# A change to a kernel

A Trainium2 kernel in raw Bass. Each change is traced through the code before it is run; then its result is given, and at the end why.

## The inputs

From the reference program:

~~~python
D_MODEL = 1024
BATCH = 1
SEQ = 256
DEPTH = 2
N_CONV_LAYERS = DEPTH // 2
N_ATTN_LAYERS = DEPTH - N_CONV_LAYERS
N_HEADS = 8
HEAD_DIM = D_MODEL // (2 * N_HEADS)
V_HEAD_DIM = 2 * HEAD_DIM
CONV_WIDTH = 31
FFN_CONV_WIDTH = 3
D_FF = ((8 * D_MODEL // 3 + 255) // 256) * 256
N_BUCKETS = 32
MAX_DISTANCE = 128
MAX_EXACT = N_BUCKETS // 2
Q_BLOCK = 128
EPS = 1e-6
N_MIXERS = 2
CHUNK = 64
RMS_EPS = 1e-6
RWKV_HEAD = 64
RWKV_HEADS = D_MODEL // RWKV_HEAD
DECAY_LORA = max(32, int(round(1.8 * D_MODEL ** 0.5 / 32)) * 32)
A_LORA = max(32, int(round(1.8 * D_MODEL ** 0.5 / 32)) * 32)
GATE_LORA = max(32, int(round(0.6 * D_MODEL ** 0.8 / 32)) * 32)
GN_EPS = 64e-5
N_SHIFT_MIX = 6
SGU_BLOCK = 128
D_SGU = D_MODEL
SGU_GROUPS = 8
SGU_GROUP_DIM = D_SGU // SGU_GROUPS
LN_EPS = 1e-5
D_FF_2 = -(-8 * D_MODEL // (3 * 256)) * 256
N_A = (DEPTH + 1) // N_MIXERS + (0 if N_MIXERS == 2 else 0)
N_B = DEPTH // N_MIXERS
_drawn_inputs = setup_inputs
def setup_inputs(seed=0):
    out = dict(first_inputs(seed))
    for name, value in second_inputs(seed + 1).items():
        if name != "x":
            out[name + "_2"] = value
    return out
def setup_inputs(seed=0):
    import zlib
    import numpy as np
    out = dict(_drawn_inputs(seed))
    spreads = {}
    factors = {'cm_b1': 2.966, 'rwkv_gn_b_2': 3.584, 'sgu_b_in_2': 4.847, 'sgu_ln_b_2': 8.0}
    for name, (base, spread) in spreads.items():
        noise = np.random.default_rng([zlib.crc32(name.encode()), seed]).standard_normal(out[name].shape)
        drawn = base * np.exp(spread * noise) if base else spread * noise
        out[name] = __import__('jax').numpy.asarray(drawn.astype(out[name].dtype))
    for name, factor in factors.items():
        out[name] = (out[name] * factor).astype(out[name].dtype)
    return out
~~~

## The kernel

This version passes the check below. Parts that the changes do not touch are left out, as marked.

~~~python
from contextlib import ExitStack
import math
import numpy as np
import concourse.bass as bass
from concourse import mybir
F32 = mybir.dt.float32
F32R = mybir.dt.float32r
ALU = mybir.AluOpType
ACT = mybir.ActivationFunctionType
AX_X = mybir.AxisListType.X
ds = bass.ds
P = 128
D = 1024
T = 256
DC = D // P
DFF = 2816
FC = DFF // P
# ... lines 18 to 20 left out
HEADS = 8
# ... lines 22 to 31 left out
SLOTS = 4
LEAD = 2
KT, KT_DOWN = DC, FC // 2
# ... lines 35 to 44 left out
START, COUNT, TILES, OWN = {}, {}, {}, {}
_at, _own = 0, {KT: 0, KT_DOWN: 0}
for _n, _c, _k in PHASES:
    START[_n], COUNT[_n], TILES[_n], OWN[_n] = _at, _c, _k, _own[_k]
# ... lines 49 to 93 left out
CCOL = {}
# ... lines 95 to 119 left out
def program(nc, w8, w11, wmod, par, con, xin, relb, crow, lora_in, lora_out, sgu_ws, sgu_bs, out):
    scratch = nc.dram_tensor("rel_bias_rows", (HEADS, 384), F32, kind="Internal").ap()
    with ExitStack() as ctx:
# ... lines 123 to 134 left out
        UW = KT_DOWN * P
        raw = fixed("raw", [P, SLOTS, UW])
        hi_at = top[0]
        hi = fixed("hi", [P, SLOTS, UW], F32R)
        lo_at = top[0]
        lo = fixed("lo", [P, SLOTS, UW], F32R)
# ... lines 141 to 145 left out
        inv = fixed("inv", [P, 2, T])
# ... lines 147 to 152 left out
        small = fixed("small", [P, 32])
# ... lines 154 to 165 left out
        OH = at(2, "OH", [P, DC, T], F32R)
        OL = at(3, "OL", [P, DC, T], F32R)
# ... lines 168 to 187 left out
        O = at(4, "O", [P, HEADS, T])
# ... lines 189 to 239 left out
        PS = [ctx.enter_context(nc.psum_tensor(f"ps{n}", [P, 512], F32)) for n in range(8)]
# ... lines 241 to 248 left out
        ident, ones, heads_ones = const("ident"), const("ones"), const("heads")
        raw_landed = [S(f"raw_landed{s}") for s in range(SLOTS)]
        mod_landed = [S(f"mod_landed{s}") for s in range(SLOTS)]
        hi_made, lo_made = S("hi_made"), S("lo_made")
        mm_done, evac_done = S("mm_done"), S("evac_done")
        mod_done = S("mod_done")
        par_landed, con_landed, x_landed = S("par_landed"), S("con_landed"), S("x_landed")
        operand_ready = S("operand_ready")
        ready_at, n = {}, 0
# ... lines 258 to 272 left out
        def wait(eng, sem, value):
            if isinstance(value, int) and value <= 0:
                return
            eng.wait_ge(sem, value)
        def bodies(eng, name, body, peel_first=False, peel_last=False, peel_all=False):
            n = COUNT[name] // SLOTS
            if peel_all:
                for i in range(n):
                    body(i, i == n - 1)
                return
            a, b = int(peel_first), n - int(peel_last)
            for i in range(min(a, n)):
                body(i, i == n - 1)
            if b - a > 1:
                with eng.Fori(a, b) as i:
                    body(i, False)
            elif b - a == 1:
                body(a, a == n - 1)
            if b < n and b >= a:
                body(b, True)
        def next_tiles(name):
            k = NAMES.index(name) + 1
            return TILES[NAMES[k]] if k < len(NAMES) else None
# ... lines 296 to 309 left out
        def _(sp):
            sp.dma_start(cond[:], crow.to_broadcast([P, D])).then_inc(S("c_landed"), 16)
            def load_mod(m, s):
                wait(sp, mod_done, slot_free(m, s) if isinstance(m, int) else m - 1)
                sp.dma_start(modraw[:, s], wmod[ds(m, 1)].rearrange("a p n -> p (a n)")).then_inc(mod_landed[s], 16)
            def load_unit(name, i, r):
                kt = TILES[name]
                src = w8 if kt == KT else w11
                wait(sp, lo_made, START[name] - 3 + r + 4 * i)
# ... lines 319 to 323 left out
            def distance_biases():
                sp.wait_ge(S("bias_rows"), 1)
                sp.dma_start(scratch, xt[0:HEADS].rearrange("p a t -> p (a t)")[:, 0:384]).then_inc(S("rows_stored"), 16)
                sp.wait_ge(S("rows_stored"), 16)
                sp.wait_ge(mod_done, 96)
                skewed = bass.AP(tensor=scratch.tensor, offset=0, ap=[[1, P], [384, HEADS], [1, T]])
                sp.dma_start(biasrev[:], skewed).then_inc(S("bias_landed"), 16)
            def lora_weights():
                sp.wait_ge(evac_done, START["rw_k"])
                sp.dma_start(l1[:], lora_in.rearrange("p (c n) -> p c n", c=DC)).then_inc(S("lora_landed"), 16)
                sp.dma_start(l2[:], lora_out.rearrange("p (c n) -> p c n", c=3)).then_inc(S("lora_landed"), 16)
            def gating_weights():
                sp.wait_ge(evac_done, START["sgu_v"])
                sp.dma_start(wsr[:], sgu_ws.rearrange("p (g j) -> p g j", g=DC)).then_inc(S("sgu_landed"), 16)
                sp.dma_start(bsb[:].rearrange("p g i -> p (g i)"), sgu_bs.to_broadcast([P, D])
                             ).then_inc(S("sgu_landed"), 16)
            after_four = {"att_q": distance_biases, "rw_k": lora_weights,
                          "sgu_v": gating_weights}
            sp.dma_start(X[:], xin.rearrange("p (c t) -> p c t", c=DC)).then_inc(x_landed, 16)
            for m in range(MOD_START):
                load_mod(m, m % SLOTS)
# ... lines 345 to 350 left out
            def body(name, i):
                for r in range(SLOTS):
                    if r >= LEAD or name != "conv_up" or not isinstance(i, int) or i:
                        load_unit(name, i, r)
                    if r == SLOTS - 1:
                        rides = name, i, 0
                    elif isinstance(i, int) and i == 0:
                        before = NAMES[max(NAMES.index(name) - 1, 0)]
                        rides = before, COUNT[before] // SLOTS - 1, r + 1
                    else:
                        rides = name, i - 1, r + 1
                    if rides[0] != name or r == SLOTS - 1 or not isinstance(i, int) or i:
                        load_riders(*rides)
            for name in NAMES:
                if name == "conv_down":
                    sp.dma_start(con_sb[:, EARLY:NCONST], con[:, EARLY:NCONST]).then_inc(S("rest_landed"), 16)
                    sp.dma_start(small[0:32, 16:24], relb).then_inc(S("rest_landed"), 16)
                if name in after_four:
                    body(name, 0)
                    after_four[name]()
                    body(name, 1)
                else:
                    bodies(sp, name, lambda i, last: body(name, i), peel_first=True,
# ... lines 374 to 379 left out
        def _(pe):
            def keep_busy(n, bank, width=T):
                for _ in range(n):
                    pe.matmul(PS[bank][:, 0:width], ones, con_sb[:, 0:width], start=True, stop=True)
            def early_taps(c, q):
                pe.wait_ge(S("diags_made"), c + 1)
                pe.wait_ge(evac_done, 2 * c + 2)
                wait(pe, S("cv_ready"), c - 1)
                for j in range(PE_TAPS):
                    ins = pe.matmul(PS[5 + 2 * q][:, 0:T], diags[:, q, j],
                                    upad[:].rearrange("p c t -> p (c t)")[:, ds((PAD + T) * c + j, T)],
                                    start=(j == 0), stop=(j == PE_TAPS - 1))
                ins.then_inc(S("taps_done"), 1)
# ... lines 393 to 403 stand in the diff
                        pe.wait_ge(lo_made, u + 1)
                        if not (fresh and isinstance(i, int) and i == 0):
                            wait(pe, evac_done, u - 3)
                        elif r == 0:
                            pe.wait_ge(evac_done, start)
                        for k in range(kt):
                            if r == 0 or (down and r == 1):
                                pe.wait_ge(S("hidden_split") if down else operand_ready, ready_at[name] + k0 + k + 1)
                            w = slice(k * P, (k + 1) * P)
                            first = k == 0 and (not down or r % 2 == 0)
                            final = k == kt - 1 and (not down or r % 2 == 1)
                            pe.matmul(bank[:, 0:T], lo[:, r, w], oh[:, k0 + k], start=first, stop=False)
                            pe.matmul(bank[:, 0:T], hi[:, r, w], ol[:, k0 + k], start=False, stop=False)
                            ins = pe.matmul(bank[:, 0:T], hi[:, r, w], oh[:, k0 + k], start=False, stop=final)
                            if after_chunk and isinstance(i, int) and i == 0 and r == 0:
                                after_chunk(k)
                            if beside and isinstance(i, int) and i == 0 and r == 0 and k < kt - 1:
                                keep_busy(1, 7, beside)
# ... lines 422 to 428 stand in the diff
                        keep_busy(1, 7)
                    pe.wait_ge(ready, base + c + 1)
                    ins = pe.matmul(STAT[:, columns:columns + T], ones, src[:, c], start=(c == 0), stop=(c == DC - 1))
                ins.then_inc(done, 1)
            def norm(n):
                sum_chunks(S("xsq_ready"), DC * n, SQ, T, S("xstat_done"))
            def first_layer(name, n):
                def stat(k):
                    pe.wait_ge(S("xsq_ready"), DC * n + k + 1)
                    return pe.matmul(STAT[:, T:2 * T], ones, Y[:, k], start=(k == 0), stop=(k == DC - 1))
                def after_chunk(k):
                    if k >= 2:
                        stat(k - 2)
                def between(i, r):
# ... lines 443 to 451 stand in the diff
                pe.matmul(STAT[:, 0:T], ones, SQ[:, DC - 1], start=False, stop=True).then_inc(S("ystat_done"), 1)
                keep_busy(then, 7)
            pe.wait_ge(con_landed, 16)
            norm(0)
            pe.wait_ge(mod_done, 11)
            keep_busy(14, 7)
            layer("conv_up", OH, OL, between_conv_units)
            keep_busy(5, 6)
# ... lines 460 to 464 left out
            keep_busy(2, 0)
            for c in range(DC):
                pe.wait_ge(S("cvsq_ready"), c + 1)
                ins = pe.matmul(PS[6][:, 0:T], ones, SQ[:, c], start=(c == 0), stop=(c == DC - 1))
            ins.then_inc(S("cv_var"), 1)
            keep_busy(9, 0)
            out_layer("conv_down", OH, OL, 0, 0)
            pe.wait_ge(S("rest_landed"), 32)
            pe.matmul(PS[6][0:HEADS, 0:384], small[0:32, 16:24], con_sb[0:32, CCOL["bucket"]:CCOL["bucket"] + 384],
                      start=True, stop=True).then_inc(S("rows_done"), 1)
# ... lines 475 to 481 stand in the diff
            def transposes(count, src, banks, copied, done):
                for g in range(count):
                    wait(pe, copied, g - len(banks) + 1)
                    for q in range(4):
                        ins = pe.transpose(PS[banks[g % len(banks)]][:, q * P:(q + 1) * P], src(g, q), ident)
                    ins.then_inc(done, 1)
            pe.wait_ge(evac_done, START["att_k"])
# ... lines 489 to 491 left out
            pe.wait_ge(evac_done, START["att_out"])
            pe.wait_ge(S("vt_copied"), 4)
            pe.matmul(PS[5][:, 0:2], ones, small[:, 2:4], start=True, stop=True).then_inc(S("lam_sum"), 1)
            NA = 2 * HEADS
            def scores(n):
                h, qb = n // 2, n % 2
                nk = P * (qb + 1)
                wait(pe, S("att_scaled"), n - 1)
                for c in range(2):
                    rows = slice(HEAD_DIM * c, HEAD_DIM * (c + 1))
# ... lines 502 to 505 left out
            for n in range(NA + 2):
                if n + 1 < NA:
                    scores(n + 1)
                if 1 <= n <= NA:
# ... lines 510 to 513 left out
                    wait(pe, S("aT_copied"), m - 1)
                    for kb in range(m % 2 + 1):
                        ins = pe.transpose(PS[4 + m % 2][:, kb * P:(kb + 1) * P], aa[:, m % 2, kb * P:(kb + 1) * P], ident)
                    ins.then_inc(S("aT_done"), 1)
                if n >= 2:
                    m = n - 2
                    pe.wait_ge(S("aT_copied"), m + 1)
                    wait(pe, S("o_copied"), m - 1)
# ... lines 522 to 524 left out
                    ins.then_inc(S("pv_done"), 1)
            for c in range(HEADS):
                pe.wait_ge(S("osq_ready"), c + 1)
                w = CCOL["whole_row"] + 7 - c
                ins = pe.matmul(PS[0][0:HEADS, 0:T], con_sb[:, w:w + HEADS], SQ[:, c], start=(c == 0), stop=(c == HEADS - 1))
            ins.then_inc(S("ostat_done"), 1)
            keep_busy(4, 7)
            pe.wait_ge(S("oinv_ready"), 1)
            for c in range(HEADS):
                wait(pe, S("o_normed"), c - 2)
                pe.matmul(PS[1 + c % 3][:, 0:T], ident[0:HEADS, c:c + 1].to_broadcast([HEADS, P]), inv[0:HEADS, 0],
                          start=True, stop=True).then_inc(S("o_spread"), 1)
# ... lines 537 to 543 stand in the diff
            def half_sums(dst, src, c):
                w = CCOL["half_row"] + 14 - 2 * c
                return pe.matmul(dst, con_sb[:, w:w + RH], src, start=(c == 0), stop=(c == DC - 1))
            def spread_halves(dst, head_rows, rows, c):
                return pe.matmul(dst, head_rows[:, c * P:(c + 1) * P], rows, start=True, stop=True)
            def kk_sum(c):
                pe.wait_ge(S("kksq_ready"), c + 1)
                half_sums(PS[4][0:RH, 0:T], (root, inv)[c % 2][:, 0], c).then_inc(S("kk_summed"), 1)
# ... lines 552 to 558 stand in the diff
                for j in range(2):
                    pe.wait_ge(S("xs_ready"), DC * j + k + 1)
                    ins = pe.matmul(PS[j][LORA * j:LORA * (j + 1), 0:T], l1[:, k, LORA * j:LORA * (j + 1)], xs[j][:, k],
                                    start=(k == 0), stop=(k == DC - 1))
                    if k == DC - 1:
                        ins.then_inc(S("lora1_done"), 1)
            kk_sum(DC - 1)
            pe.wait_ge(evac_done, START["rw_r"])
# ... lines 567 to 572 left out
            for j in range(3 * DC):
                bank = PS[5 + j % 3]
                wait(pe, S("lora2_used"), j - 2)
                if j < 2 * DC:
                    c, b = j // 2, j % 2
                    rows = slice(LORA * b, LORA * (b + 1))
                    pe.wait_ge(S("lora1_used"), b + 1)
                    ins = pe.matmul(bank[:, 0:T], l2[rows, 0, c * P:(c + 1) * P], root[rows, 0], start=True, stop=True)
                else:
# ... lines 582 to 584 left out
                    ins = pe.matmul(bank[:, 0:T], l2[:, 2, c * P:(c + 1) * P], inv[:, 0], start=False, stop=True)
                ins.then_inc(S("lora2_done"), 1)
            def kk_spreads(i, r):
# ... lines 588 to 592 left out
                for c in range(3 * k, min(3 * k + 3, DC)):
                    wait(pe, S("kk_ready"), c - 2)
                    spread_halves(PS[5 + c % 3][:, 0:T], head_rows_k, inv[0:RH, 1], c).then_inc(S("kk_spread"), 1)
            layer("rw_r", RH2, RL2, kk_spreads, peel_first=True)
# ... lines 597 to 614 left out
            layer("rw_v", OH, OL, second_products, peel_first=True)
            pe.wait_ge(evac_done, START["rw_out"])
# ... lines 617 to 621 left out
            for g in range(8):
                wait(pe, S("rwt_copied"), g - 3)
                for q in range(4):
                    ins = pe.transpose(PS[g % 4][:, q * P:(q + 1) * P], rw_src(g, q), ident)
                ins.then_inc(S("rwt_done"), 1)
            def gram(tb, bs, banks):
                for q in range(4):
                    for b, p in zip(bs, banks):
                        rows, tok, c = rows_of(b), slice(tb * P, (tb + 1) * P), 4 * (b // 2) + q
                        pe.matmul(PS[p + q // 2][:, (q % 2) * T:(q % 2 + 1) * T], Kt_[rows, c, tok],
                                  AR[rows, c, tb].rearrange("p a t -> p (a t)"), start=True, stop=True)
                    for b, p in zip(bs, banks):
                        rows, tok, c = rows_of(b), slice(tb * P, (tb + 1) * P), 4 * (b // 2) + q
# ... lines 635 to 644 left out
            def first_t(tb):
                pe.wait_ge(S("level_by_act"), tb + 1)
                pe.wait_ge(S("level_by_dve"), tb + 1)
                for n in range(RH * tb, RH * (tb + 1)):
                    to = slice((n % RH) * BLK, (n % RH + 1) * BLK)
# ... lines 650 to 669 left out
            def z_part(k):
                tb, g = PAIRS[k]
                pe.wait_ge(S("apb_made"), 2 * k + 2)
                wait(pe, S("yc_copied"), k)
# ... lines 674 to 772 left out
            for c in range(DC):
                wait(pe, S("gn_scaled"), c - 2)
                spread_halves(PS[5 + c % 3][:, 0:T], head_rows_y, inv[0:RH, 0], c).then_inc(S("gn_spread"), 1)
# ... lines 776 to 781 left out
            def gate_sums(i, r):
                if 4 * i + r == 0:
                    pe.wait_ge(evac_done, START["sgu_u"])
# ... lines 785 to 801 left out
            for g in range(DC):
                wait(pe, S("sgu_used"), g - 1)
# ... lines 804 to 810 left out
        def _(act):
            def weights_hi(name, i, r, kt):
                u = START[name] + 4 * i + r + LEAD
                s = (r + LEAD) % SLOTS
                act.wait_ge(raw_landed[s], 16 * (START[name] // 4 + (r + LEAD) // SLOTS + 1) + 16 * i)
                wait(act, mm_done, u - 3)
                act.activation(hi[:, s, 0:kt * P], raw[:, s, 0:kt * P], ACT.Copy).then_inc(hi_made, 1)
            def layer(name, evacuate, peel_first=False, hold=False):
                start, kt, nxt = START[name], TILES[name], next_tiles(name)
                def body(i, last):
                    for r in range(SLOTS):
                        if not (last and r >= LEAD):
                            weights_hi(name, i, r, kt)
                        elif nxt and not hold:
                            weights_hi(name, i, r, nxt)
                        evacuate(i, r, start + 4 * i + r)
                bodies(act, name, body, peel_first=peel_first or start == 0, peel_last=(nxt != kt or start == 0))
            def copy_out(dst, func=ACT.Copy, b=None):
                def evacuate(i, r, u):
                    act.wait_ge(mm_done, u + 1)
# ... lines 831 to 836 left out
                    ins.then_inc(evac_done, 1)
                return evacuate
            flatY, flatSQ = (x[:].rearrange("p c t -> p (c t)") for x in (Y, SQ))
            def with_square(n, down, gain, biased=False):
# ... lines 841 to 843 left out
                def evacuate(i, r, u):
                    if down and r % 2 == 0:
                        return
                    act.wait_ge(mm_done, u + 1)
                    c = 2 * i + r // 2 if down else 4 * i + r
                    src = PS[r - 1 if down else r][:, 0:T]
                    if biased:
                        act.activation(flatSQ[:, ds(T * c, T)], src, ACT.Square, bias=par_sb[:, ds(COL["cm_b2"] + c, 1)]
                                       ).then_inc(S("ysq_ready"), 1)
                        act.activation(flatY[:, ds(T * c, T)], src, ACT.Identity, scale=gain(c), bias=bgain[:, ds(c, 1)]
                                       ).then_inc(evac_done, 1)
                    else:
                        act.activation(flatSQ[:, ds(T * c, T)], src, ACT.Square).then_inc(S("ysq_ready"), 1)
                        act.activation(flatY[:, ds(T * c, T)], src, ACT.Copy, scale=gain(c)
                                       ).then_inc(evac_done, 2 if down else 1)
# ... lines 859 to 866 left out
            def scaled_hi(n, gain):
                for c in range(0, DC, 2):
                    wait_x(act, n - 1, c)
                    for k in (c, c + 1):
                        act.activation(OH[:, k], X[:, k], ACT.Copy, scale=gain(k)).then_inc(S("oh_ready"), 1)
# ... lines 872 to 895 left out
            def conv_ffn_up(name, l):
                def evacuate(i, r, u):
# ... lines 898 to 901 left out
                    act.wait_ge(mm_done, u + 1)
                    wait(act, S("prod_made"), pair - 1)
                    act.activation(tmp[:, kind, q], PS[r][:, 0:T], ACT.Identity, scale=flatpar[:, ds(w, 1)],
                                   bias=flatpar[:, ds(b, 1)]).then_inc(S("tap2_made"), 1)
                    if kind == 1:
                        act.wait_ge(evac_done, u)
# ... lines 908 to 926 left out
            def diagonals(c, q):
                wait(act, S("taps_done"), c - 1)
# ... lines 929 to 933 left out
            for s in range(LEAD):
                act.wait_ge(raw_landed[s], 16)
                act.activation(hi[:, s, 0:KT * P], raw[:, s, 0:KT * P], ACT.Copy).then_inc(hi_made, 1)
            norm(0, [(OH, 0, 0)])
            def conv_up(i, r, u):
                if r % 2:
                    act.wait_ge(mm_done, u + 1)
                    c = 2 * i + r // 2
                    wait(act, evac_done, START["conv_up"] + 4 * i + r - 3)
# ... lines 943 to 952 left out
            for c in range(DC):
# ... lines 954 to 956 left out
                act.activation(OH[:, c], Y[:, c], ACT.Copy).then_inc(S("oh_ready"), 1)
# ... lines 958 to 976 left out
            act.wait_ge(evac_done, START["att_q"])
            layer("att_q", copy_out(Q))
            act.wait_ge(S("lam_sum"), 1)
            act.activation(small[:, 4:6], PS[5][:, 0:2], ACT.Exp).then_inc(S("lam_exp"), 1)
            NA = 2 * HEADS
            for n in range(NA + 2):
                if n < NA:
                    nk, s = P * (n % 2 + 1), n % 2
                    act.wait_ge(S("att_negmax"), n + 1)
                    wait(act, S("att_probs"), n - 1)
                    for c in range(2):
                        act.activation(pr[:, s, c, 0:nk], ss[:, s, c, 0:nk], ACT.Exp, scale=-1.0,
                                       bias=small[:, 8 + 2 * s + c:9 + 2 * s + c],
                                       accum_out=small[:, 12 + 2 * s + c:13 + 2 * s + c]).then_inc(S("att_exp"), 1)
                if 1 <= n <= NA:
# ... lines 992 to 994 left out
                    wait(act, S("pv_done"), m - 1)
                    act.activation(aT[:, m % 2, 0:nk], PS[4 + m % 2][:, 0:nk], ACT.Copy).then_inc(S("aT_copied"), 1)
                if n >= 2:
# ... lines 998 to 1001 left out
                    if m % 2:
                        act.wait_ge(S("o_copied"), m + 1)
                        act.activation(SQ[:, m // 2], O[:, m // 2], ACT.Square).then_inc(S("osq_ready"), 1)
            take_root(root[0:HEADS, 0], PS[0][0:HEADS, 0:T], 1 / P, eps[0:HEADS], S("ostat_done"), 1, S("oroot_ready"))
            for c in range(DC):
                act.wait_ge(S("o_normed"), c + 1)
                act.activation(OH[:, c], O[:, c], ACT.Copy).then_inc(S("oh_ready"), 1)
# ... lines 1009 to 1020 left out
            def keys_out(i, r, u):
                k = 4 * i + r
                act.wait_ge(mm_done, u + 1)
                wait(act, S("kk_summed"), k - 1)
                act.activation((root, inv)[k % 2][:, 0], PS[r][:, 0:T], ACT.Square, scale=col("k_k", k)
                               ).then_inc(S("kksq_ready"), 1)
                act.activation(K_[:, k], PS[r][:, 0:T], ACT.Copy).then_inc(evac_done, 1)
# ... lines 1028 to 1040 left out
            act.activation(inv[:, 0], PS[3][:, 0:T], ACT.Sigmoid).then_inc(S("lora1_used"), 1)
            for j in range(3 * DC):
                act.wait_ge(S("lora2_done"), j + 1)
                src = PS[5 + j % 3][:, 0:T]
                if j == 2 * DC:
                    act.activation(inv[0:RH, 1], PS[4][0:RH, 0:T], ACT.Sqrt).then_inc(S("kkroot_ready"), 1)
# ... lines 1047 to 1131 left out
            for c in range(DC):
                act.wait_ge(S("yg_ready"), c + 1)
                act.activation(OH[:, c], Yc[:, c], ACT.Copy).then_inc(S("oh_ready"), 1)
# ... lines 1135 to 1141 left out
            def gelu_out(dst, first, k):
                act.wait_ge(S("gelu_input"), first + k + 1)
                act.activation(dst[:, k], tmp[:, k % 4, 0], ACT.Gelu, bias=col("sgu_b_in", (DC if dst is Vs_ else 0) + k)
                               ).then_inc(evac_done, 1)
# ... lines 1146 to 1171 left out
            for c in range(DC):
                act.wait_ge(S("us_ready"), c + 1)
                act.activation(OH[:, c], Us_[:, c], ACT.Copy).then_inc(S("oh_ready"), 1)
# ... lines 1175 to 1181 left out
        def _(dve):
            chain = Chain(dve, S("dve_chain"))
            stt = dve.scalar_tensor_tensor
            def weights_lo(name, i, r, kt):
# ... lines 1186 to 1188 left out
                dve.tensor_tensor(lo[:, s, 0:kt * P], raw[:, s, 0:kt * P], hi[:, s, 0:kt * P].bitcast(F32), ALU.subtract
                                  ).then_inc(lo_made, 1)
# ... lines 1191 to 1194 left out
            def layer(name, evacuate=None, peel_all=False, peel_first=False, hold=False):
                start, kt, nxt = START[name], TILES[name], next_tiles(name)
                def body(i, last):
                    for r in range(SLOTS):
                        if not (last and r >= LEAD):
                            weights_lo(name, i, r, kt)
                        elif nxt and not hold:
                            weights_lo(name, i, r, nxt)
                        if evacuate:
                            evacuate(i, r, start + 4 * i + r)
                        for m, s, landed in riders(name, i, r):
                            mod_unit(m, s, landed)
                if peel_all:
                    for i in range(COUNT[name] // SLOTS):
                        body(i, i == COUNT[name] // SLOTS - 1)
                else:
                    bodies(dve, name, body, peel_first=peel_first, peel_last=(nxt != kt))
# ... lines 1212 to 1214 left out
            def residual(n, next_gain=None):
                invert(inv[:, 0], root[:, 0], S("yroot_ready"), n + 1)
                pairs = DC // 2
                def scale(p):
                    dve.tensor_tensor(Y[:, 2 * p:2 * p + 2], Y[:, 2 * p:2 * p + 2],
                                      inv[:, 0].unsqueeze(1).to_broadcast([P, 2, T]), ALU.mult).then_inc(S("y_scaled"), 1)
# ... lines 1221 to 1241 left out
            def scaled_lo(c, gain):
                oh_count[0] += 1
                dve.wait_ge(S("oh_ready"), oh_count[0])
                stt(out=OL[:, c], in0=X[:, c], scalar=gain(c), in1=OH[:, c].bitcast(F32), op0=ALU.mult, op1=ALU.subtract
                    ).then_inc(operand_ready, 1)
            def late_inverse(n):
                invert(inv[:, 1], root[:, 1], S("xroot_ready"), n + 1)
            def low_part(src, h, l, c, shift=None):
# ... lines 1250 to 1256 left out
                ins.then_inc(operand_ready, 1)
# ... lines 1258 to 1298 left out
            def first_lo(s):
                dve.wait_ge(hi_made, s + 1)
                dve.tensor_tensor(lo[:, s, 0:KT * P], raw[:, s, 0:KT * P], hi[:, s, 0:KT * P].bitcast(F32), ALU.subtract
                                  ).then_inc(lo_made, 1)
# ... lines 1303 to 1314 left out
            def conv_up(i, r, u):
# ... lines 1316 to 1319 left out
                stt(out=upad[:, c, PAD:], in0=PS[r - 1][:, 0:T], scalar=col("cm_b1", c), in1=tmp[:, 0, r // 2],
                    op0=ALU.add, op1=ALU.mult).then_inc(evac_done, 2)
                dve.wait_ge(evac_done, u + 1)
# ... lines 1323 to 1360 left out
            dve.tensor_tensor(xt[0:HEADS].rearrange("p a t -> p (a t)")[:, 0:384], PS[6][0:HEADS, 0:384],
                              con_sb[0:HEADS, CCOL["future"]:CCOL["future"] + 384], ALU.add).then_inc(S("bias_rows"), 1)
            pair0 = {n: FC * k for k, n in enumerate(UP)}
            def product(q, pair, a, b):
                dve.wait_ge(S("silu_made"), pair + 1)
                wait(dve, S("hidden_split"), pair - 1)
                dve.tensor_tensor(tmp[:, 3, q], a, b, ALU.mult).then_inc(S("prod_made"), 1)
            def conv_ffn_up(name, l):
                units0 = 2 * FC * l
                def evacuate(i, r, u):
# ... lines 1371 to 1375 left out
                    stt(out=t[:, 1:], in0=PS[r][:, 0:T - 1], scalar=par_sb[:, ds(w + 2 * FC, 1)], in1=t[:, 1:],
                        op0=ALU.mult, op1=ALU.add).then_inc(S("tap1_made"), 1)
                    dve.wait_ge(S("tap1_made"), unit + 1)
                    stt(out=t[:, 2:], in0=PS[r][:, 0:T - 2], scalar=par_sb[:, ds(w, 1)], in1=t[:, 2:],
                        op0=ALU.mult, op1=ALU.add).then_inc(evac_done, 1)
                    if kind == 1:
                        dve.wait_ge(evac_done, u + 1)
                        product(q, pair0[name] + 2 * i + q, tmp[:, 2, q], tmp[:, 1, q])
                layer(name, evacuate, peel_first=(l == 0))
            def glu_up(name, n):
                def evacuate(i, r, u):
# ... lines 1387 to 1389 left out
                    if isinstance(i, int) and i == 0 and r == 1:
                        late_inverse(n)
                    pair = pair0[name] + 2 * i + q
                    dve.wait_ge(mm_done, u + 1)
                    dve.tensor_tensor(tmp[:, 0, q], PS[r - 1][:, 0:T], inv[:, 1], ALU.mult).then_inc(S("gate_scaled"), 1)
                    dve.tensor_tensor(tmp[:, 1, q], PS[r][:, 0:T], inv[:, 1], ALU.mult).then_inc(evac_done, 2)
                    dve.wait_ge(evac_done, u + 1)
                    product(q, pair, tmp[:, 2, q], tmp[:, 1, q])
                layer(name, evacuate, peel_first=True)
            conv_ffn_up("ffn0_up", 0)
# ... lines 1400 to 1406 left out
            def normed_out(dst, k):
                dve.wait_ge(mm_done, START["att_v" if dst is V else "att_k"] + k + 1)
                dve.tensor_tensor(dst[:, k], PS[k % 4][:, 0:T], inv[:, 1], ALU.mult).then_inc(evac_done, 1)
# ... lines 1410 to 1417 left out
            def queries_input(i, r, u):
                c = 4 * i + r
                normed_out(K, c)
                stt(out=HT[:, c], in0=X[:, c], scalar=ngain[:, 2, c:c + 1], in1=inv[:, 1], op0=ALU.mult, op1=ALU.mult
# ... lines 1422 to 1440 left out
            chain.link(dve.tensor_tensor(small[:, 6:7], small[:, 5:6], small[:, 4:5], ALU.subtract))
            dve.tensor_scalar(small[:, 7:8], small[:, 6:7], -LAMBDA_INIT, None, ALU.add).then_inc(S("lam_ready"), 1)
            dve.wait_ge(S("lam_ready"), 1)
            neg_lam = small[:, 7:8]
            NA = 2 * HEADS
            rs = small[:, 24:28]
            for n in range(NA + 1):
                if n < NA:
                    h, qb, s = n // 2, n % 2, n % 2
                    nk = P * (qb + 1)
                    wait(dve, S("att_exp"), 2 * n - 2)
                    dve.wait_ge(S("att_scores"), n + 1)
                    for c in range(2):
                        ins = stt(out=ss[:, s, c, 0:nk], in0=PS[2 * s + c][:, 0:nk], scalar=-HEAD_DIM ** -0.5,
# ... lines 1455 to 1457 left out
                    dve.tensor_reduce(small[:, 8 + 2 * s:10 + 2 * s], ss[:, s, :, 0:nk], AX_X, ALU.min
                                      ).then_inc(S("att_negmax"), 1)
                if n >= 1:
# ... lines 1461 to 1463 left out
                    chain.link(dve.reciprocal(rs[:, 2 * s:2 * s + 2], small[:, 12 + 2 * s:14 + 2 * s]))
                    wait(dve, S("aT_done"), m - 1)
                    chain.link(dve.tensor_scalar(aa[:, s, 0:nk], pr[:, s, 1, 0:nk], rs[:, 2 * s + 1:2 * s + 2], neg_lam,
                                                 ALU.mult, ALU.mult))
                    stt(out=aa[:, s, 0:nk], in0=pr[:, s, 0, 0:nk], scalar=rs[:, 2 * s:2 * s + 1], in1=aa[:, s, 0:nk],
                        op0=ALU.mult, op1=ALU.add).then_inc(S("att_probs"), 1)
            chain.link(dve.tensor_scalar(small[:, 0:1], col("subln_g"), 1.0 - LAMBDA_INIT, None, ALU.mult))
            dve.wait_ge(S("oroot_ready"), 1)
            dve.reciprocal(inv[0:HEADS, 0], root[0:HEADS, 0]).then_inc(S("oinv_ready"), 1)
            for c in range(DC + 2):
                if c < DC:
                    dve.wait_ge(S("o_spread"), c + 1)
                    stt(out=O[:, c], in0=O[:, c], scalar=small[:, 0:1], in1=PS[1 + c % 3][:, 0:T], op0=ALU.mult, op1=ALU.mult
                        ).then_inc(S("o_normed"), 1)
                if c >= 2:
                    low_part(O, OH, OL, c - 2)
            layer("att_out")
            residual(2)
            norm(3, [(own_gain(ngain, 3), OH, OL, 48 + 24)])
            conv_ffn_up("ffn1_up", 1)
            layer("ffn1_down")
            residual(3)
            invert(inv[:, 1], root[:, 1], S("xroot_ready"), 5)
            chain.add(dve.memset(H[:, :, 0:1], 0.0))
            def mixed(dst, j, c, sem):
                stt(out=dst, in0=XX[:, c], scalar=col("mix", DC * j + c), in1=H[:, c, 1:], op0=ALU.mult, op1=ALU.add
                    ).then_inc(sem, 1)
            def mixed_xt(j, n, c):
                wait(dve, operand_ready, ready_at["rw_k"] + DC * n + c - 3)
                mixed(xt[:, c % 4], j, c, S("xt_ready"))
            def mixed_lo(n, h, l, c):
                dve.wait_ge(S("xh_ready"), DC * n + c + 1)
                dve.tensor_tensor(l[:, c], xt[:, c % 4], h[:, c].bitcast(F32), ALU.subtract).then_inc(operand_ready, 1)
            for p in range(DC // 2 + 1):
                c = 2 * p
                if c < DC:
                    for k in (c, c + 1):
                        stt(out=H[:, k, 1:], in0=X[:, k], scalar=col("norm_g2", k), in1=inv[:, 1], op0=ALU.mult, op1=ALU.mult
# ... lines 1502 to 1510 left out
                if p:
                    for k in (c - 2, c - 1):
                        mixed_lo(0, OH, OL, k)
# ... lines 1514 to 1525 left out
            layer("rw_k", low_rank_inputs, peel_all=True)
# ... lines 1527 to 1530 left out
            dve.wait_ge(mm_done, START["rw_r"])
            for c in range(DC + 2):
                if c < DC:
                    mixed_xt(2, 2, c)
                if c >= 2:
                    mixed_lo(2, OH, OL, c - 2)
# ... lines 1537 to 1545 left out
            for g in range(4):
                js = slice(4 * g, 4 * g + 4)
                dve.tensor_tensor(cum[:, js], cum[:, js], mid[:, 0, js].unsqueeze(2).to_broadcast([P, 4, P + 1]), ALU.subtract
                                  ).then_inc(S("cum_ready"), 1)
            dve.wait_ge(S("kkroot_ready"), 1)
            chain.link(dve.tensor_scalar(inv[0:RH, 1], inv[0:RH, 1], 1e-12, None, ALU.max))
            dve.reciprocal(inv[0:RH, 1], inv[0:RH, 1]).then_inc(S("kkinv_ready"), 1)
            def flat_blocks(x, p):
                return x[:, 2 * p:2 * p + 2].rearrange("p c (b t) -> p (c b) t", b=2)
            def key_direction(c):
                dve.wait_ge(S("kk_spread"), c + 1)
                stt(out=KK[:, c], in0=K_[:, c], scalar=col("k_k", c), in1=PS[5 + c % 3][:, 0:T], op0=ALU.mult, op1=ALU.mult
                    ).then_inc(S("kk_ready"), 1)
            def removal_in(p):
                dve.wait_ge(S("kk_ready"), 2 * p + 2)
                dve.wait_ge(S("e1_ready"), p + 1)
                stt(out=AR[:, 2 * p:2 * p + 2, :, 0], in0=KK[:, 2 * p:2 * p + 2].rearrange("p c (b t) -> p c b t", b=2),
# ... lines 1563 to 1604 left out
            def key_scaling(i, r, u):
# ... lines 1606 to 1616 left out
                if k == 2:
                    chain.add(dve.tensor_tensor(dec[:], E1[:, 0::2, P], E2[:, 1::2, 0], ALU.mult))
                    dve.wait_ge(evac_done, START["rw_v"])
# ... lines 1620 to 1641 left out
            both = con_sb[:, CCOL["before"]:CCOL["before"] + 2 * P].unsqueeze(1).to_broadcast([P, 2, 2 * P])
            def over_heads(m):
                return m.unsqueeze(1).to_broadcast([P, 4, P])
            def gram_masks(k, b, p):
                dve.wait_ge(S("gram_done"), 2 * k + b % 2 + 1)
                wait(dve, S("yc_done"), k - 1)
# ... lines 1648 to 1672 left out
            for tb in range(2):
                dve.wait_ge(S("level_done"), tb + 3)
                dve.tensor_copy(TT[2 * BLK:3 * BLK, RH * tb:RH * (tb + 1), 3 * BLK:],
                                blocks_of(PS[2 * tb + 1], slice(2 * BLK, 3 * BLK), BLK)).then_inc(S("level_by_dve"), 1)
            tt_base(2)
            for tb in range(2):
                dve.wait_ge(S("level_done"), tb + 5)
                dve.tensor_copy(X64[tb][RN:P, 8:], blocks_of(PS[2 * tb + 1], slice(RN, P), RN)).then_inc(S("level_by_dve"), 1)
# ... lines 1681 to 1702 left out
            for g in range(4):
                dve.wait_ge(S("gnsum_done"), g + 1)
                y = Yc[:, 2 * g:2 * g + 2].rearrange("p c t -> p (c t)")
                stt(out=y, in0=PS[g][:, :], scalar=-1 / RN, in1=y, op0=ALU.mult, op1=ALU.add).then_inc(S("gn_centred"), 1)
# ... lines 1707 to 1709 left out
            dve.reciprocal(inv[0:RH, 0], root[0:RH, 0]).then_inc(S("gninv_ready"), 1)
# ... lines 1711 to 1725 left out
            def gelu_input(k, start):
                dve.wait_ge(mm_done, start + k + 1)
                dve.wait_ge(evac_done, start + k - 3)
                dve.tensor_tensor(tmp[:, k % 4, 0], PS[k % 4][:, 0:T], inv[:, 1], ALU.mult).then_inc(S("gelu_input"), 1)
# ... lines 1730 to 1758 left out
            for g in range(DC):
                dve.wait_ge(S("spatial_done"), g + 1)
                t = xt[:, g % 2].rearrange("p (n i) -> p n i", n=2)
                dve.tensor_tensor(t, PS[6 + g % 2][:, 0:T].rearrange("p (n i) -> p n i", n=2),
                                  bsb[:, g].unsqueeze(1).to_broadcast([P, 2, P]), ALU.add).then_inc(S("sgu_used"), 1)
# ... lines 1764 to 1774 left out
        def _(pool):
            def add_up(n):
                for c in range(1, DC - 1):
                    pool.wait_ge(S("ysq_ready"), DC * n + c + 1)
                    wait(pool, S("sq_added"), (DC - 2) * n + c - 1)
# ... lines 1780 to 1799 left out
            def make_head_rows(dst):
                pool.tensor_copy(dst.rearrange("p (h i) -> p h i", h=RH),
                                 ident[0:RH, 0:RH].unsqueeze(2).to_broadcast([RH, RH, RN])).then_inc(S("head_rows_made"), 1)
            pool.wait_ge(operand_ready, ready_at["rw_v"] + DC)
# ... lines 1804 to 1810 left out
            pool.wait_ge(mm_done, START["rw_out"])
# ... lines 1812 to 1893 left out
~~~

## The check

Each version is built for the chip and then run in the instruction-level simulator with its race detector on. The run must end, and the outputs must be finite and agree with the reference within bounds. A version can fail by a data race, a semaphore race, a deadlock, NaN or inf, wrong values, a read of memory that it has not written, or a refusal by the build. The simulator fills memory that was never written with NaN and refuses most reads of bytes that still belong to an earlier tile. The race detector takes semaphore waits and drains, with what follows from them, as order. Queue order serves between TensorE's matmuls and transposes, except in the row-tile case below; on another engine it does not order a compute instruction's write after an earlier compute instruction's read, whatever the distance. It also counts as data races, when nothing orders them, two engines on one PSUM bank and 32-partition quadrant, reads included; two matmuls from different row tiles of one tiling mode into one bank and quadrant; and two Pool instructions in which different Q7 cores both read or both write the same 16 partitions, the cores being counted from each operand's start partition. A wait on an engine's compute instruction covers its earlier compute instructions. Most reads of SBUF or PSUM bytes last written under another tensor's name are refused, padding included.

## Change 1, to the kernel above

~~~diff
--- before.py
+++ after.py
@@ -393,11 +393,38 @@
             def between_conv_units(i, r):
                 if r % 2 == 0 and not (isinstance(i, int) and 2 * i + r // 2 == 0):
                     early_taps(2 * i + (r // 2 - 1), (r // 2 + 1) % 2)
-            def layer(name, oh, ol, between=None, peel_first=False, fresh=False, after_chunk=None, beside=0):
+            def two_units(name, oh, ol, fresh, after_chunk, beside):
+                start = START[name]
+                for r in range(2):
+                    pe.wait_ge(lo_made, start + r + 1)
+                    if not fresh:
+                        wait(pe, evac_done, start + r - 3)
+                    elif r == 0:
+                        pe.wait_ge(evac_done, start)
+                for k in range(KT):
+                    pe.wait_ge(operand_ready, ready_at[name] + k + 1)
+                    w = slice(k * P, (k + 1) * P)
+                    for r in range(2):
+                        pe.matmul(PS[r][:, 0:T], lo[:, r, w], oh[:, k], start=(k == 0), stop=False)
+                        pe.matmul(PS[r][:, 0:T], hi[:, r, w], ol[:, k], start=False, stop=False)
+                        ins = pe.matmul(PS[r][:, 0:T], hi[:, r, w], oh[:, k], start=False, stop=(k == KT - 1))
+                        if k == KT - 1:
+                            ins.then_inc(mm_done, 1)
+                    if after_chunk:
+                        after_chunk(k)
+                    if beside and k < KT - 1:
+                        keep_busy(1, 7, beside)
+            def layer(name, oh, ol, between=None, peel_first=False, fresh=False, after_chunk=None, beside=0, together=False):
                 kt, start = TILES[name], START[name]
                 down = kt == KT_DOWN
                 def body(i, last):
-                    for r in range(SLOTS):
+                    both = together and isinstance(i, int) and i == 0
+                    if both:
+                        two_units(name, oh, ol, fresh, after_chunk, beside)
+                        for r in range(2):
+                            if between:
+                                between(i, r)
+                    for r in range(2 if both else 0, SLOTS):
                         u = start + 4 * i + r
                         k0 = kt * (r % 2) if down else 0
                         bank = PS[r - r % 2 if down else r]
@@ -422,7 +449,7 @@
                         ins.then_inc(mm_done, 1)
                         if between:
                             between(i, r)
-                bodies(pe, name, body, peel_first=(start == 0) or peel_first)
+                bodies(pe, name, body, peel_first=(start == 0) or peel_first or together)
             def sum_chunks(ready, base, src, columns, done):
                 for c in range(DC):
                     if base and c:
@@ -443,9 +470,9 @@
                     if isinstance(i, int) and i == 0 and r == 0:
                         stat(DC - 2)
                         stat(DC - 1).then_inc(S("xstat_done"), 1)
-                layer(name, OH, OL, between, peel_first=True, fresh=True, after_chunk=after_chunk)
+                layer(name, OH, OL, between, fresh=True, after_chunk=after_chunk, together=True)
             def out_layer(name, oh, ol, n, then):
-                layer(name, oh, ol)
+                layer(name, oh, ol, together=(TILES[name] == KT))
                 pe.wait_ge(S("sq_added"), (DC - 2) * (n + 1))
                 pe.matmul(STAT[:, 0:T], ones, SQ[:, 0], start=True, stop=False)
                 pe.wait_ge(S("ysq_ready"), DC * (n + 1))
@@ -475,7 +502,7 @@
             keep_busy(8, 7)
             norm(1)
             keep_busy(8, 7)
-            layer("ffn0_up", OH, OL, peel_first=True, beside=P)
+            layer("ffn0_up", OH, OL, beside=P, together=True)
             out_layer("ffn0_down", GH, GL, 1, 13)
             first_layer("att_v", 2)
             layer("att_k", OH, OL)
@@ -537,7 +564,7 @@
             out_layer("att_out", OH, OL, 2, 10)
             norm(3)
             keep_busy(8, 7)
-            layer("ffn1_up", OH, OL, peel_first=True, beside=P)
+            layer("ffn1_up", OH, OL, beside=P, together=True)
             out_layer("ffn1_down", GH, GL, 3, 10)
             norm(4)
             keep_busy(20, 7)
@@ -552,7 +579,7 @@
             def kk_sums(i, r):
                 if 4 * i + r:
                     kk_sum(4 * i + r - 1)
-            layer("rw_k", OH, OL, kk_sums, peel_first=True, beside=P)
+            layer("rw_k", OH, OL, kk_sums, beside=P, together=True)
             pe.wait_ge(S("lora_landed"), 32)
             pe.wait_ge(evac_done, START["rw_k"] + 6)
             for k in range(DC):
~~~

### Trace

1. Hunks in order.
   - Hunk 1 adds `two_units`. It writes PS[0] and PS[1], reads slots 0 and 1 of `lo` and `hi` plus `oh` and `ol`, waits on `lo_made`, `evac_done` and `operand_ready`, and increments `mm_done`. `layer` gains `together`, runs units 0 and 1 through it, then calls `between(0, 0)` and `between(0, 1)`, and loops r over 2..3.
   - Hunk 2 peels the first trip when `together`.
   - Hunk 3: `first_layer` uses `together=True`, and `out_layer` uses it when TILES is KT.
   - Hunks 4 and 5: `ffn0_up` and `ffn1_up`, with `beside=P`.
   - Hunk 6: `rw_k`, with `kk_sums` between.

2. Counts on `mm_done`. For k = 0..6 nothing increments. At k = 7, r = 0 the third matmul gives START+1, then r = 1 gives START+2. The Trainium skill's tensor-engine page states that matmuls start and complete in program order, so START+1 still means that PS[0] is finished. The remaining r = 2, 3 give START+3 and START+4. Each unit still increments once, so consumers' thresholds keep their meaning.

3. Accumulation. Do interleaved groups clear each other? Unit 0 starts in PS[0] and unit 1 in PS[1], each with `start=(k == 0)` on its first matmul. The PSUM page limits the clearing to one bank and its written quadrants. `after_chunk` writes STAT and `keep_busy` writes bank 7, neither being banks 0 or 1 as far as the printed lines show (STAT's definition is left out). Shapes are unchanged: [P, P] stationary, [P, 256] moving, and 256 fp32 in a 2 KiB bank.

4. Weights. Slots 0 and 1 hold units START and START+1. The new code waits for `lo_made` START+1 and START+2 before the first chunk. Could lo of unit START+1 need `mm_done` of unit START? `weights_hi` for unit u waits for `mm_done` u-3, so unit START+1 needs START-2, and unit START+2 needs START-1. Both come from the preceding layer. In `layer` with r >= LEAD on the last trip and no `hold`, the next layer's first two units are prepared before this layer starts. No cycle shows here.

5. `rw_k` and `kk_sums`. `between(0, 0)` does nothing, and `between(0, 1)` runs `kk_sum(0)`, waiting for `kksq_ready` 1. ACT's `keys_out` for k = 0 needs `mm_done` START+1 and no `kk_summed`; k = 1 needs none either; k = 2 needs `kk_summed` 1, which `kk_sum(0)` supplies. The cycle does not form.

6. `first_layer`. `stat(0)` to `stat(5)` are still issued after chunks 2 to 7, and `between(0, 0)` issues `stat(6)` and `stat(7)` with `xstat_done` after both units. The statistics are merely later. The fresh wait `evac_done >= start` stands before both banks' first writes.

7. Banks 0 and 1 against earlier work, now that unit 1 starts at chunk 0. Formerly PS[1]'s first write came after unit 0 had waited for all eight operand chunks. Now it needs only `ready_at[name] + 1`. Who else last uses PS[1] before each such layer? For `att_out`, the code immediately before it is
   `wait(pe, S("o_normed"), c - 2)` and `pe.matmul(PS[1 + c % 3][:, 0:T], ident[0:HEADS, c:c + 1]...).then_inc(S("o_spread"), 1)`.
   The banks for c = 0..7 are 1, 2, 3, 1, 2, 3, 1, 2. The last writer of PS[1] is c = 6. Its reader is DVE's `stt(out=O[:, c], ... in1=PS[1 + c % 3][:, 0:T] ...)` at c = 6, which raises `o_normed` to 7.

8. Which waits stand between spread 6 and the new write? Spread 7 waits for `o_normed` >= 5, so only the reads for c = 0..4 are covered. Then comes `out_layer("att_out", OH, OL, 2, 10)`, directly after the loop by its line number. `TILES["att_out"]` is KT, since it consumes OH with eight chunks. `two_units` waits for `lo_made` START+1 and START+2, and for `evac_done` START-3 and START-2. The PE has already passed `evac_done >= START["att_out"]`, so the latter hold. ACT's `layer("att_q", copy_out(Q))` has no hold and prepares the next layer's hi; the matching DVE call is left out. As in step 4, its lo tiles belong to the preceding layer, before this normalisation loop.

9. Does `operand_ready` close it? DVE's loop runs c = 0..9: for c < 8 the `stt`, then for c >= 2 `low_part(O, OH, OL, c - 2)`, which increments `operand_ready`. Chunk 0 is ready in trip c = 2, after `o_normed` 3. The read of PS[1] at c = 6 precedes chunk 4's `low_part`, in the same trip. Thus `operand_ready >= ready_at + 1` covers nothing of trip 6. In the old order unit 1 followed unit 0's wait for chunk 7, made in trip 9, which covered every read.

10. A concrete run: DVE finishes trip 4's `stt`, `o_normed` is 5, and spread 7 issues. DVE still has `low_part(2)`, trip 5's `stt` and `low_part(3)` ahead. Chunk 0 is already ready, so PE issues three matmuls into PS[0] and then `PS[1][:, 0:T]` with `start=True`. That overwrites spread 6 before, or while, DVE reads it. No semaphore from DVE's trip-6 read reaches the PE before this write. PS[0] was read by ACT's `take_root` for `oroot_ready`, and the chain through `oinv_ready` covers that read, so bank 0 is closed. At k = 0 bank 1 stays open. Chunks 1 to 3 do not cover the read either.

11. Other users. The ffn layers follow `norm`, whose statistics use STAT. After down layers the accumulators are PS[0] and PS[2], with `evac_done` rising by 2. Before `rw_out` and `sgu_out` the deciding lines are partly left out, and no finding rests on them.

12. Forecast. The counts, slots and accumulation groups hold, and no deadlock shows. The first failure to expect is in `att_out`: the PE's first write of unit 1 into PS[1] is unordered with DVE's `o_normed` read at c = 6. Wrong values could follow from the same overwrite, but the missing order is what the race detector meets first.

Verdict before the run: it fails with a data race (chance of passing: 5 in 100).

### Result

The version failed with a data race.

~~~text
PsumBankConflict: PSUM bank conflict (core 0): DVE READ(ps1) and the earlier PE WRITE(ps1) both use PSUM bank 1, partitions 0-31, and nothing orders them: the earlier instruction is PE instruction #3115 and engine DVE is only synchronized with PE instructions through #3098.
Prior Instruction I-3082 :  PE Matmult out=[dt.float32@ps1_set:[[512, 128], [1, 256]]] in=[dt.float32r@OH_71_set+512:[[2048, 128], [1, 256]], dt.float32r@lo_51_set+1664:[[5632, 128], [1, 128]]] start_tensor_calc=False stop_tensor_calc=False tile_size=(128, 128) tile_position=(0, 0) 
Current Instruction I-11334 : DVE TensorScalarPtr wait:S[o_spread]>=7 out=[dt.float32@O_93_set+1536:[[2048, 128], [1, 256]]] in=[dt.float32@O_93_set+1536:[[2048, 128], [1, 256]], dt.float32@small_62_set:[[32, 128], [1, 1]], dt.float32@ps1_set:[[512, 128], [1, 256]]] op0=AluOpType.mult reverse0=False op1=AluOpType.mult reverse1=False apply_transpose=False is_tensor_scalar_addr=False is_scalar_tensor_tensor=True is_tensor_tensor_scan=False negate_second_output=False  update:S[o_normed]++1
~~~

## Trying a fix

Steps 7 to 10 found it. `O_93_set+1536` with `S[o_spread]>=7` is DVE's read at c = 6. I-3082 reads `lo_51_set+1664`, slot 1, and `OH_71_set+512`: unit 1, chunk 2, into `ps1`. PE must wait for `o_normed` 7 before `att_out`.

~~~diff
--- before.py
+++ after.py
@@ -562,4 +562,5 @@
                 pe.matmul(PS[1 + c % 3][:, 0:T], ident[0:HEADS, c:c + 1].to_broadcast([HEADS, P]), inv[0:HEADS, 0],
                           start=True, stop=True).then_inc(S("o_spread"), 1)
+            pe.wait_ge(S("o_normed"), HEADS - 1)
             out_layer("att_out", OH, OL, 2, 10)
             norm(3)
~~~

The wait for 7 covers DVE's reads of PS[1] at c = 0, 3 and 6. Banks 2 and 3 keep the order given by unit 0's eight chunks. All eight spreads are issued before the wait, so DVE can reach `o_normed` 7 without `att_out` and no deadlock arises. The remaining risk is a similar hidden conflict before `rw_out` or `sgu_out`, whose preceding lines are partly left out. Chance of passing: 85 in 100.

The patched version passed the check.

The run confirms the fix for `att_out` and shows no second fault before `rw_out` or `sgu_out`; the version was not run on a chip. The wait cures the fault and keeps `two_units` everywhere. It gives up an overlap: unit 0's chunks 0 to 3 can no longer run before DVE's `stt` at c = 6 has finished, though `PS[0]` was free. A wait before unit 1's first matmul would release only unit 0's chunk 0.

## Why change 1 failed

The deciding rule is in the check's text: two engines on one PSUM bank and 32-partition quadrant need an order, reads included. The Trainium skill's PSUM page agrees: simultaneous access by TensorE and VectorE is a hardware error, and an overwrite before the read loses the spread value. A chip would be exposed (not run). Before the change, unit 1 followed unit 0's waits for all eight chunks, and those covered every spread's read.

The trace in hindsight. The forecast was right. Steps 7 to 10 decided it: the bank of c = 6, the `o_normed` 5 bound, and the chunk order in DVE's loop. Step 10's run used chunk 0, while the message reports chunk 2; step 10 also left chunks 1 to 3 open, so this is the same fault. The patched version keeps `two_units` in every place, so under this check the doubts about `mm_done` counts, accumulation groups, weight slots and `kk_sums` are settled. Steps 3, 8 and 11 leaned partly on left-out lines: STAT's definition, DVE's `att_q` call, and the code before `rw_out` and `sgu_out`.

To carry over. When a loop interchange makes a PSUM bank's first write come earlier, look for the last accesses to that bank by other engines, reads included, and check that the waits now passed before the write still cover them.
